# A change to a kernel

A Trainium2 kernel in raw Bass. Each change is traced through the code before it is run; then its result is given, and at the end why.

## The inputs

From the reference program:

~~~python
D_MODEL = 1024
BATCH = 1
SEQ = 512
DEPTH = 2
GRID_W = 64
CTX_LEN = 256
MIX_WIDTH = D_MODEL
F_GROUPS = 4
F_CH = MIX_WIDTH // 2 // F_GROUPS
F_WIDTH = F_GROUPS * F_CH
H_DIFF = 4
DH = MIX_WIDTH // 2 // H_DIFF // 2
DV = 2 * DH
QK_WIDTH = H_DIFF * 2 * DH
ATT_WIDTH = H_DIFF * DV
F0 = 0
Q0 = F0 + F_WIDTH
K0 = Q0 + QK_WIDTH
V0 = K0 + QK_WIDTH
G0 = V0 + ATT_WIDTH
EVEN_IN = G0 + MIX_WIDTH
CONV_WIDTH = MIX_WIDTH
CONV_K = 3
ODD_IN = 4 * CONV_WIDTH
N_EVEN = (DEPTH + 1) // 2
N_ODD = DEPTH // 2
ROPE_BASE = 10000.0
Q_BLOCK = 128
EPS = 1e-6
ATTN_SCALE = DH ** -0.5
HEAD_DIM = 64
A_HEADS = 8
A_KV = 2
B_HEADS = 8
B_KV = 2
C_HEADS = 16
D_FF = 2816
WINDOW = 128
NA_KH = 8
NA_KW = 16
ROPE_THETA = 10000.0
EVEN_IN_2 = (A_HEADS + 2 * A_KV + B_HEADS + 2 * B_KV) * HEAD_DIM
EVEN_OUT = (A_HEADS + B_HEADS) * HEAD_DIM
ODD_IN_2 = 3 * C_HEADS * HEAD_DIM
ODD_OUT = C_HEADS * HEAD_DIM
NEG_INF = -1e30
_drawn_inputs = setup_inputs
def setup_inputs(seed=0):
    out = dict(first_inputs(seed))
    for name, value in second_inputs(seed + 1).items():
        if name != "x":
            out[name + "_2"] = value
    return out
def setup_inputs(seed=0):
    import zlib
    import numpy as np
    out = dict(_drawn_inputs(seed))
    spreads = {}
    factors = {'even_q_norm': 8.0,
     'even_k_norm': 8.0,
     'even_lambda_q1': 8.0,
     'even_subln': 6.927,
     'mix_norm_2': 2.692,
     'a_q_norm_2': 8.0,
     'a_k_norm_2': 8.0,
     'b_sink_2': 64.0,
     'c_rel_bias_2': 7.107}
    for name, (base, spread) in spreads.items():
        noise = np.random.default_rng([zlib.crc32(name.encode()), seed]).standard_normal(out[name].shape)
        drawn = base * np.exp(spread * noise) if base else spread * noise
        out[name] = __import__('jax').numpy.asarray(drawn.astype(out[name].dtype))
    for name, factor in factors.items():
        out[name] = (out[name] * factor).astype(out[name].dtype)
    return out
~~~

## The kernel

This version passes the check below. Parts that the changes do not touch are left out, as marked.

~~~python
import math
from contextlib import ExitStack
import concourse.bass as bass
from concourse import mybir
import numpy as np
P = 128
F32 = mybir.dt.float32
F32R = mybir.dt.float32r
ALU = mybir.AluOpType
ACT = mybir.ActivationFunctionType
AX = mybir.AxisListType
D = 1024
TOK = 512
CTX = 256
KEYS = TOK + CTX
DH = 64
# ... lines 17 to 21 left out
KT = D // P
# ... lines 23 to 25 left out
SPLIT = 2
EPS = 1e-6
LN_EXP = "natural_log_exp_and_others"
LAM_INIT = 0.8 - 0.6 * math.exp(-0.3 * 0)
# ... lines 30 to 34 left out
RAW0, SPL0 = {}, {}
# ... lines 36 to 42 left out
VEC = {}
# ... lines 44 to 47 left out
    VEC[_name] = _c
    _c += _n
NVEC = _c
SCALE = DH ** -0.5
CALLS = []
# ... lines 53 to 65 left out
    return sum(1 for x in CALLS[:c] if (x[2] is not None if what == "norm" else x[4]))
# ... lines 67 to 69 left out
def build(nc, wstream, vecs, lams, xt, ctxt, cmat, rope, dft, wmask, nmask, nbias, out):
    with ExitStack() as ctx:
# ... lines 72 to 80 left out
        vec = sb("vec", [P, NVEC])
        mat = sb("mat", [P, 5, P])
        rt = sb("rt", [P, 4, TOK])
        tb = sb("tb", [P, 8, TOK])
        nb = sb("nb", [P, 5, TOK])
        par = sb("par", [P, 120])
        tiny = sb("tiny", [P, 64])
        still = sb("still", [P, 4])
        c_win = sb("c_win", [P, KT, 40])
        pb = ctx.enter_context(nc.psum_tensor("pb", [P, 8, 512], F32))
        ident, ones, bones, rot_axial, rot_1d = (mat[:, i, :] for i in range(5))
# ... lines 92 to 95 left out
        def vcol(name, i=0):
            return vec[:, VEC[name] + i:VEC[name] + i + 1]
# ... lines 98 to 105 left out
        PTA = [[area(3072 * b + 1536 * s, 6, 2 * P) for s in range(2)] for b in range(2)]
        YA = [area(6144 + 4096 * s, KT, TOK) for s in range(2)]
        H = [area(4096 * s, KT, TOK) for s in range(2)]
# ... lines 109 to 120 left out
        O_P = [tb[:, :, :].rearrange("p a b -> p (a b)")[:, 3 * P * i:3 * P * (i + 1)] for i in range(10)]
        def bias_buffer(hp):
            if hp % 2:
                return nb[:, 0:2, :].rearrange("p a b -> p (a b)")[:, 0:6 * P]
            return rt[:, 2:4, :].rearrange("p a b -> p (a b)")[:, 2 * P:8 * P]
# ... lines 126 to 131 stand in the diff
        C_BANKS = (4, 5)
        CT_BANKS = (2, 3, 6)
        P_ROWS = ((5, 3), (0, 1), (2, 4), (6, 7))
        SINK = 3 * P
        def late(v):
# ... lines 137 to 144 left out
        W = (w_hi, w_lo)
        s_raw = [sem(f"raw_loaded{i}") for i in range(RAW)]
        s_hi, s_half = sem("w_hi_split"), sem("w_hi_half_split")
# ... lines 148 to 151 left out
        s_ev = sem("banks_evacuated")
        s_ld = {n: sem("loaded_" + n) for n in ("vec", "mat", "x", "ctx", "rope", "dft", "dftc", "x2", "wmask", "lams",
# ... lines 154 to 157 left out
        s_par = sem("params_ready")
# ... lines 159 to 168 left out
        s_row = sem("modulation_rows")
        s_turned = sem("modulation_turned")
        s_czero = sem("c_windows_zeroed")
        s_cwin = sem("c_window_written")
        s_fold = sem("fold_matrix_written")
# ... lines 174 to 180 stand in the diff
        ft = {n: sem("ffn_" + n) for n in ("s", "a", "ahi", "alo")}
        NORMS = ["n0", "n0c", "n1", "n2", "n3", "n4", "n5", "n6", "n7", "n8"]
        ns = {n: sem(f"norm_{n}") for n in ("sq", "acc", "ss", "ln", "rs", "t", "hi", "lo")}
        s_out = sem("stored")
        TILE0, tiles = {}, 0
        for name, n in [("gate_in", 8), ("fourier", 4), ("k", 4), ("q", 4), ("v", 4), ("even_out", 8),
# ... lines 187 to 191 left out
        FFN_X = {"ffn0": "n2", "ffn1": "n4", "ffn2": "n5", "ffn3": "n7"}
        FFN_NEXT = {"ffn0": "n3", "ffn1": "n5", "ffn2": "n6", "ffn3": "n8"}
        FFN_NUM = {"ffn0": 0, "ffn1": 1, "ffn2": 2, "ffn3": 3}
# ... lines 195 to 211 left out
        def _(sp):
# ... lines 213 to 221 left out
            for n, (seg, groups) in enumerate(SEGMENTS):
# ... lines 223 to 232 left out
                elif groups > RAW:
                    with sp.Fori(1, groups // RAW) as t:
# ... lines 235 to 238 left out
        def _(pool):
            pool.memset(still[:, :], 0.0).then_inc(s_still, 1)
            pool.wait_ge(s_still, 1)
            def split(g, n, t=0, guard=True):
                j = n % RAW
                pool.wait_ge(s_raw[j], t * 16 + 16 * (g // RAW + 1))
                if guard:
                    pool.wait_ge(s_group, t * RAW + (n - SPLIT + 1))
                pool.tensor_tensor(still[:, 0:1], still[:, 1:2], still[:, 2:3], ALU.add)
                pool.tensor_scalar(w_hi[:, n % SPLIT, :], raw[:, j, :], 1.0, 1.0, ALU.mult, ALU.mult)\
                    .then_inc(s_hi, 1)
                pool.wait_ge(s_hi, t * RAW + (n + 1))
# ... lines 251 to 257 stand in the diff
                pool.tensor_tensor(still[:, 0:1], still[:, 1:2], still[:, 2:3], ALU.add)
# ... lines 259 to 265 stand in the diff
                ins = pool.tensor_tensor(w_lo[:, n % SPLIT, cols], raw[:, j, cols], w_hi[:, n % SPLIT, cols].bitcast(F32),
                                         ALU.subtract)
                if half == 1:
                    ins.then_inc(s_split, 1)
            def sinks(w):
# ... lines 271 to 274 left out
                for side in range(2):
                    h = 4 * side + (w % 16) // 4
                    pool.tensor_tensor(tb[:, P_ROWS[w % 4][side], SINK:SINK + 1], vcol("sink", h), still[:, 1:2],
                                       ALU.add).then_inc(bt["sink"], 1)
            def bias_mask(w):
# ... lines 280 to 286 left out
                for side in range(2):
                    b0 = 3 * P * side + first
                    pool.tensor_tensor(O_P[2 * (w % 5) + side][:, 0:n], bias_buffer(hp)[:, b0:b0 + n],
                                       masks[:, at_mask:at_mask + n], ALU.add).then_inc(ct["bm"], 1)
            for seg, groups in SEGMENTS:
                if seg.startswith("ada"):
# ... lines 293 to 304 stand in the diff
                    for i in range(groups):
                        split(g0 + i, n0 + i)
                        if 2 <= i < 6:
                            half = E_VP[(i - 2) // 2][i % 2]
                            pool.memset(half.rearrange("p s k c -> p (s k c)").bitcast(F32), 0.0).then_inc(s_zero, 1)
                    continue
                if seg == "even2_out":
# ... lines 312 to 318 stand in the diff
                        pool.wait_ge(bt["r"], w + 1)
                        for side in range(2):
                            p = tb[:, P_ROWS[w % 4][side], (0 if w < 16 else SINK - n):(n if w < 16 else SINK)]
                            pool.tensor_scalar(p, p, tiny[:, 40 + 2 * (w % 4) + side:41 + 2 * (w % 4) + side], 1.0,
                                               ALU.mult, ALU.mult).then_inc(bt["p"], 1)
                    for i in range(2, groups):
                        split(g0 + i, n0 + i)
                    continue
                if seg == "odd2_qk":
                    pool.wait_ge(s_ld["nmask"], 16)
                    pool.wait_ge(ns["lo"], norm0("n6", "lo") + KT)
                    for i in range(3):
                        split(g0 + i, n0 + i)
                    for w in range(32):
                        bias_mask(w)
                        i = 3 if w == 0 else (w + 7) // 2
                        if (w == 0 or w % 2 == 1) and i < groups:
# ... lines 336 to 344 left out
        def _(pe):
            def arrived(n, t=0):
                pe.wait_ge(s_split, t + (n + 1))
            def bank_free(tile_no, t=0):
                if not (isinstance(t, int) and tile_no + t < 4):
                    pe.wait_ge(s_ev, t + (tile_no - 3))
# ... lines 351 to 400 left out
            def ada_pair(u):
                for i in (2 * u, 2 * u + 1):
                    g = RAW0["ada1"] + i
                    pe.wait_ge(s_raw[g % RAW], 16 * (g // RAW + 1))
                    q = i // 4
                    for kk in range(2):
                        k, c = 2 * (i % 4) + kk, 2 * (i % 2) + kk
                        mm = pe.matmul(pb[32 * c:32 * c + 32, 0, :], c_win[:, k, 7 - q:39 - q],
                                       raw[:, g % RAW, kk * TOK:(kk + 1) * TOK], start=(i < 2),
                                       stop=(i >= COUNT["ada1"] - 2))
                    mm.then_inc(s_ada, 1)
            def fold_rows(src, bank):
                for q in range(4):
                    mm = pe.matmul(pb[:, bank, 8 * q:8 * q + 8], src[:, q * P:(q + 1) * P], fold, start=True, stop=True)
                mm.then_inc(s_turned, 1)
# ... lines 416 to 465 left out
            for m in range(4):
# ... lines 467 to 470 left out
                pe.wait_ge(s_ev, TILE0["k"] + m - 1 if m >= 2 else TILE0["k"])
# ... lines 472 to 492 left out
            pe.wait_ge(s_ev, TILE0["v"])
# ... lines 494 to 520 left out
            def turn_a(u):
                pe.wait_ge(at["p"], u + 1)
                for half in range(2):
                    if u >= 1:
                        pe.wait_ge(at["lo"], 2 * (u - 1) + half + 1)
                    elif half == 0:
                        pe.wait_ge(s_ev, TILE0["even_out"])
                    for c in range(3):
                        k = 3 * half + c
                        mm = pe.transpose(pb[:, 2 + half, c * P:(c + 1) * P], pbuf(u)[:, k * P:(k + 1) * P], ident)
                    mm.then_inc(at["t"], 1)
            def values_a(p, part):
                h, t0 = p // 2, 2 * (p % 2) * P
                if part == 0:
                    pe.wait_ge(at["lo"], 4 * p + 4)
                    if p % 2 == 0 and h >= 1:
                        pe.wait_ge(at["ob"], h)
                for k in range(3 * part, 3 * part + 3):
                    for i, (a, b) in enumerate(PASSES):
                        mm = pe.matmul(pb[:, 1, t0:t0 + 2 * P], VA[a][:, k, h * P:(h + 1) * P], PTA[p % 2][b][:, k, :],
                                       start=(k == 0 and i == 0), stop=(k == 5 and i == 2))
# ... lines 542 to 597 stand in the diff
                bank_free(TILE0["odd_in"] + j)
                group(j, SPL0["odd_in"] + j, lambda b, k: H[b][:, k, :])
            with pe.Fori(1, 8) as t:
                for j in range(4):
                    bank_free(TILE0["odd_in"] + j, t * 4)
                    group(j, SPL0["odd_in"] + j, lambda b, k: H[b][:, k, :], None, t * 4)
            for m in range(8):
                bank_free(TILE0["odd_out"] + m)
                group(m % 4, SPL0["odd_out"] + m, lambda b, k: YO[b][:, k, :],
                      (lambda k: pe.wait_ge(ht["ylo"], k + 1)) if m == 0 else None)
            def ffn(name):
                n0, t0, norm, i = SPL0[name], TILE0[name], FFN_X[name], FFN_NUM[name]
                for j in range(4):
                    bank_free(t0 + j)
                    group(j, n0 + j, lambda b, k: H[b][:, k, :], h_ready(norm) if j == 0 else None,
# ... lines 613 to 636 left out
            def turn_v(i):
                pe.wait_ge(s_ev, TILE0["even2"] + 11 + i)
# ... lines 639 to 643 left out
            def scores_b(w):
# ... lines 645 to 647 left out
                elif w >= 18:
                    pe.wait_ge(bt["mx"], w - 1)
                lo, hi = (0, 4) if g == 0 else (chunks_of(j)[0], chunks_of(j)[-1] + 1)
# ... lines 651 to 673 left out
            def values_b(half, side):
                head = half // 2
# ... lines 676 to 742 left out
            def scores_c(w):
# ... lines 744 to 747 left out
                lo, hi = chunks_of(j)[0], chunks_of(j)[-1] + 1
# ... lines 749 to 809 left out
        def _(act):
# ... lines 811 to 832 left out
            eps_col = tiny[:, 0:1]
# ... lines 834 to 845 left out
            act.wait_ge(ns["ss"], norm0("n0", "ss") + 1)
# ... lines 847 to 853 left out
            act.activation(tb[0:8, 2, :], pb[0:8, 0, :], ACT.Copy).then_inc(s_row, 1)
# ... lines 855 to 860 left out
            act.dma_start(nb[:, 0, 0:256], dft[:, 4096:4352]).then_inc(s_ld["dftc"], 16)
            act.dma_start(tb[:, :, :].rearrange("p a b -> p (a b)"), dft[:, 0:4096]).then_inc(s_ld["dft"], 16)
            for m in range(8):
                act.wait_ge(s_group, SPL0["gate_in"] + m + 1)
                act.activation(x[:, m, :], pb[:, m % 4, :], ACT.Silu).then_inc(s_ev, 1)
                if m == 3:
                    act.wait_ge(s_ld["dftc"], 16)
                    act.activation(DFTC[0], nb[:, 0, 0:256], ACT.Copy).then_inc(s_dft_hi, 1)
# ... lines 869 to 873 left out
            for m in range(6):
                if m < 4:
# ... lines 876 to 878 left out
                    act.activation(FU[m % 2][0], pb[:, m % 4, :], ACT.Copy).then_inc(s_fu_hi, 1)
                if 1 <= m < 5:
                    g = m - 1
                    for half in range(2):
# ... lines 883 to 885 left out
                        act.activation(FAB[g % 2][0][:, 2 * half:2 * half + 2, :].rearrange("p a b -> p (a b)"),
                                       pb[:, 4 + half, :], ACT.Copy).then_inc(s_fab_hi, 1)
            def qk_square(c, bank):
                n = CALLS[c][5]
                act.activation(sq[n != TOK][:, 0:n], pb[:, bank, 0:n], ACT.Square).then_inc(s_qsq, 1)
            def qk_rest(c, dst):
                _, _, gain, _, roped, n = CALLS[c]
                if gain is not None:
# ... lines 894 to 897 left out
                    act.activation(nb[:, 4, 0:n], sd[:, 0:n], ACT.Exp, scale=-0.5).then_inc(s_qrs, 1)
                act.wait_ge(s_qm, c + 1)
                act.activation(dst, tb[:, 4, 0:n], ACT.Copy).then_inc(s_qhi, 1)
            act.wait_ge(s_f2, 4)
            act.dma_start(tb[:, 7, 0:256], lams).then_inc(s_ld["lams"], 16)
            for m in range(4):
# ... lines 904 to 907 left out
                qk_rest(2 * m + 1, KA[0][:, m, TOK:KEYS])
            for m in range(4):
                act.wait_ge(s_group, SPL0["q"] + m + 1)
                qk_square(8 + m, m % 4)
                qk_rest(8 + m, QA[0][:, m, :])
# ... lines 913 to 933 stand in the diff
                    h = (u - 10) // 4
# ... lines 935 to 958 stand in the diff
            act.dma_start(x[:, :, :], xt).then_inc(s_ld["x2"], 16)
            def next_norm(norm, m, evacuated):
                act.wait_ge(s_ev, evacuated)
                if norm in LATER:
                    gain, i = LATER[norm]
                    scale = vec[:, VEC[gain] + i + m:VEC[gain] + i + m + 1] if isinstance(m, int) else \
                        vec[:, bass.ds(m + (VEC[gain] + i), 1)]
                    act.activation(tile(H[0], m), xtile(m), ACT.Copy, scale=scale).then_inc(ns["hi"], 1)
# ... lines 967 to 971 left out
            def hi_tiles(norm, shift=None, permute=False):
                for k in range(KT):
# ... lines 974 to 977 left out
                    if shift is None:
                        act.activation(dst, src, ACT.Copy).then_inc(ns["hi"], 1)
                    else:
                        act.activation(dst, src, ACT.Identity, bias=par[:, shift + k:shift + k + 1])\
                            .then_inc(ns["hi"], 1)
            tail("n1", TILE0["even_out"])
            hi_tiles("n1", 56)
            with act.Fori(0, 8) as t:
                act.wait_ge(s_group, t * 4 + (SPL0["odd_in"] + 4))
                act.activation(tb[:, 3, :], pb[:, 3, :], ACT.Silu).then_inc(ht["s"], 1)
                act.wait_ge(s_ev, t * 4 + (TILE0["odd_in"] + 4))
                act.activation(tile(YO[0], t), tb[:, 6, :], ACT.Copy).then_inc(ht["yhi"], 1)
            act.preload_act_table_set(LN_EXP)
            tail("n2", TILE0["odd_out"])
            def ffn(name):
                t0, i, nxt = TILE0[name], FFN_NUM[name], FFN_NEXT[name]
                with act.Fori(0, JT // 2) as t:
                    for j in range(2):
                        act.wait_ge(s_ev, t * 4 + (t0 + 2 * j + 1))
# ... lines 997 to 1024 left out
            for w in range(32 + 6):
                for s in half_side(w - 1):
                    if s % 4 == 3:
                        head = s // 4
                        act.wait_ge(bt["o"], 2 * head + 2)
# ... lines 1030 to 1041 left out
                if w < 32:
# ... lines 1043 to 1051 left out
                    for side in range(2):
                        p, col = tb[:, P_ROWS[w % 4][side], (0 if g == 0 else SINK - n):(n if g == 0 else SINK + 1)], \
                            2 * (w % 4) + side
                        act.activation(p, pb[:, S_BANKS[w % 2][side], 0:n] if g == 0 else p, ACT.Exp,
                                       bias=tiny[:, 8 + col:9 + col], accum_out=tiny[:, 16 + col:17 + col])\
# ... lines 1057 to 1085 left out
            for w in range(32 + 5):
# ... lines 1087 to 1114 left out
                if w < 32:
                    hp, j = divmod(w, 4)
                    act.wait_ge(ct["mx"], w + 1)
                    for side in range(2):
                        p, col = O_P[2 * (w % 5) + side][:, 0:P * len(chunks_of(j))], 2 * (w % 4) + side
                        act.activation(p, p, ACT.Exp, bias=tiny[:, 8 + col:9 + col],
                                       accum_out=tiny[:, 16 + col:17 + col]).then_inc(ct["e"], 1)
# ... lines 1122 to 1130 left out
        def _(dve):
            chain = [0]
            def link(ins):
                chain[0] += 1
                ins.then_inc(s_dve, 1)
                dve.wait_ge(s_dve, chain[0])
# ... lines 1137 to 1154 left out
            def by_chunk(ap):
                return ap.rearrange("p (c q) -> p c q", q=4)
            both = pb[:, 4, 0:32].rearrange("p (q c w) -> p w c q", q=4, w=2)
            ada_b, norm_g = VEC["ada_b"], VEC["norm_g"]
            for which in range(2):
# ... lines 1160 to 1163 left out
                ins = dve.scalar_tensor_tensor(par[:, 16 + 8 * which:24 + 8 * which],
# ... lines 1165 to 1200 left out
            dve.tensor_tensor(DFTC[1], nb[:, 0, 0:256], DFTC[0].bitcast(F32), ALU.subtract).then_inc(s_dft_lo, 1)
# ... lines 1202 to 1205 left out
            for m in range(6):
                if m < 4:
                    dve.wait_ge(s_fu_hi, m + 1)
                    if m == 0:
                        dve.wait_ge(s_ev, TILE0["fourier"])
                    dve.tensor_tensor(FU[m % 2][1], pb[:, m % 4, :], FU[m % 2][0].bitcast(F32), ALU.subtract)\
                        .then_inc(s_ev, 1)
# ... lines 1213 to 1220 left out
                if m >= 2:
                    g = m - 2
                    dve.wait_ge(s_f2, g + 1)
                    dve.tensor_tensor(x[:, g, :], pb[:, 6, :], x[:, g, :], ALU.mult).then_inc(s_fo, 1)
            def qk_gain(c, bank):
                _, _, gain, scale, roped, n = CALLS[c]
                if gain is not None:
                    dve.wait_ge(s_qsq, calls_before(c, "norm") + 1)
                    scale = vcol(gain)
# ... lines 1230 to 1236 left out
                dve.scalar_tensor_tensor(tb[:, 1, :], pb[:, bank, :], scale, rt[:, 0 if gain is not None else 2, :],
                                         ALU.mult, ALU.mult).then_inc(s_ev, 1)
            def qk_done(c, evacuated, hi, lo):
                _, _, gain, scale, roped, n = CALLS[c]
                dve.wait_ge(s_qcx if n == CTX else s_ev, evacuated)
                last = tb[:, 0 if n == TOK else 5, 0:n]
                if roped:
# ... lines 1244 to 1246 left out
                    if gain is not None:
                        link(dve.tensor_tensor(tb[:, 3, :], tb[:, 1, :], tb[:, 2, :], ALU.add))
# ... lines 1249 to 1251 left out
                if gain is not None:
                    dve.wait_ge(s_qrs, 2 * calls_before(c, "norm") + 2)
                    dve.scalar_tensor_tensor(tb[:, 4, 0:n], last, scale, nb[:, 4, 0:n], ALU.mult, ALU.mult)\
                        .then_inc(s_qm, 1)
                else:
                    dve.tensor_tensor(tb[:, 4, 0:n], tb[:, 1, :], tb[:, 2, :], ALU.add).then_inc(s_qm, 1)
                dve.wait_ge(s_qhi, c + 1)
                dve.tensor_tensor(lo, tb[:, 4, 0:n], hi.bitcast(F32), ALU.subtract).then_inc(s_qlo, 1)
            for m in range(4):
                qk_gain(2 * m, m % 4)
                qk_gain(2 * m + 1, (m + 2) % 4)
                qk_done(2 * m, TILE0["k"] + m + 1, KA[0][:, m, 0:TOK], KA[1][:, m, 0:TOK])
                qk_done(2 * m + 1, m + 1, KA[0][:, m, TOK:KEYS], KA[1][:, m, TOK:KEYS])
# ... lines 1265 to 1306 stand in the diff
                    dve.tensor_tensor(YA[1][:, 4 + h, :], nb[:, 4, :], YA[0][:, 4 + h, :].bitcast(F32),
                                      ALU.subtract).then_inc(at["ylo"], 1)
                if 2 <= u < 18:
                    v = u - 2
                    for half in range(2):
                        cols = slice((v % 2) * P, (v % 2) * P + P)
                        dst = [PTA[v // 2 % 2][part][:, 3 * half:3 * half + 3, cols] for part in range(2)]
                        dve.wait_ge(at["hi"], 2 * v + half + 1)
# ... lines 1315 to 1325 stand in the diff
                                      ALU.subtract).then_inc(at["ylo"], 1)
# ... lines 1327 to 1339 stand in the diff
                    xm, src = by_column(xm), col_order(src)
                dve.scalar_tensor_tensor(xm, src, scale, xm, ALU.mult, ALU.add).then_inc(s_ev, 1)
            def tail(norm, seg, groups_per_tile, group0, tile0, scale, permute=False, bank0=0):
                for m in range(8):
                    dve.wait_ge(s_group, group0 + groups_per_tile * (m + 1))
                    if m == 0 and seg == "even_out":
                        dve.wait_ge(s_ld["x2"], 16)
                    update(norm, m, bank0 + m % 4, scale(m), permute)
                    if norm in LATER:
                        gain, i = LATER[norm]
                        dve.wait_ge(ns["hi"], norm0(norm, "hi") + m + 1)
                        dve.wait_ge(s_ev, tile0 + m + 1)
                        dve.scalar_tensor_tensor(H[1][:, m, :], x[:, m, :], vcol(gain, i + m),
                                                 H[0][:, m, :].bitcast(F32), ALU.mult, ALU.subtract)\
                            .then_inc(ns["lo"], 1)
                    norm_add(norm, m)
            def norm_tiles(norm, scale, shift=None, permute=False):
                dve.wait_ge(ns["rs"], norm0(norm, "rs") + 1)
                for k in range(KT + 1):
                    if k < KT:
                        norm_now(norm, k, x[:, k, :], rstd, scale(k), tb[:, k % 2, :])
                    if k >= 1:
                        q = k - 1
                        lo, hi, t_in = H[1][:, q, :], H[0][:, q, :].bitcast(F32), tb[:, q % 2, :]
                        if permute:
                            lo, hi, t_in = col_order(lo), col_order(hi), by_column(t_in)
# ... lines 1366 to 1373 left out
            with dve.Fori(0, 8) as t:
# ... lines 1375 to 1379 left out
                n0, t0 = SPL0["odd_in"], TILE0["odd_in"]
                dve.wait_ge(s_group, t * 4 + (n0 + 1))
                dve.tensor_copy(tb[:, 0, :], pb[:, 0, :]).then_inc(s_ev, 1)
                dve.wait_ge(s_group, t * 4 + (n0 + 2))
                dve.wait_ge(s_ev, t * 4 + (t0 + 1))
                dve.tensor_tensor(padded[:, 1:TOK + 1], tb[:, 0, :], pb[:, 1, :], ALU.mult).then_inc(s_ev, 1)
                dve.wait_ge(s_ev, t * 4 + (t0 + 2))
# ... lines 1387 to 1391 left out
                dve.wait_ge(s_group, t * 4 + (n0 + 3))
                dve.tensor_tensor(tb[:, 2, :], tb[:, 1, :], pb[:, 2, :], ALU.mult).then_inc(s_ev, 1)
                dve.wait_ge(ht["s"], t + 1)
                dve.wait_ge(s_ev, t * 4 + (t0 + 3))
                dve.tensor_tensor(tb[:, 6, :], tb[:, 2, :], tb[:, 3, :], ALU.mult).then_inc(s_ev, 1)
                dve.wait_ge(ht["yhi"], t + 1)
                dve.tensor_tensor(tile(YO[1], t), tb[:, 6, :], tile(YO[0], t).bitcast(F32), ALU.subtract)\
                    .then_inc(ht["ylo"], 1)
            chain[0] += 8 * LINKS
            tail("n2", "odd_out", 1, SPL0["odd_out"], TILE0["odd_out"], lambda m: par[:, 72 + m:73 + m])
            def ffn(name):
                n0, t0, i = SPL0[name], TILE0[name], FFN_NUM[name]
                dve.wait_ge(ns["rs"], norm0(FFN_X[name], "rs") + 1)
                with dve.Fori(0, JT // 2) as t:
                    for j in range(2):
                        dve.wait_ge(s_group, t * 4 + (n0 + 2 * j + 1))
                        dve.tensor_tensor(tb[:, j, :], pb[:, 2 * j, :], rstd, ALU.mult).then_inc(s_ev, 1)
                        dve.wait_ge(s_group, t * 4 + (n0 + 2 * j + 2))
# ... lines 1410 to 1450 left out
            for w in range(32 + 6):
# ... lines 1452 to 1482 left out
                for s in half_side(w - 1):
                    if s % 4 == 3:
                        head = s // 4
# ... lines 1486 to 1557 left out
def constants():
    f = np.float32
    ident, ones = np.eye(P, dtype=f), np.ones((P, P), f)
    head = np.kron(np.eye(2, dtype=f), np.ones((DH, DH), f))
# ... lines 1562 to 1571 left out
    half = DH // 2
# ... lines 1573 to 1672 left out
~~~

## The check

Each version is built for the chip and then run in the instruction-level simulator with its race detector on. The run must end, and the outputs must be finite and agree with the reference within bounds. A version can fail by a data race, a semaphore race, a deadlock, NaN or inf, wrong values, a read of memory that it has not written, or a refusal by the build. The simulator fills memory that was never written with NaN and refuses most reads of bytes that still belong to an earlier tile. The race detector takes semaphore waits and drains, with what follows from them, as order. Queue order serves between TensorE's matmuls and transposes, except in the row-tile case below; on another engine it does not order a compute instruction's write after an earlier compute instruction's read, whatever the distance. It also counts as data races, when nothing orders them, two engines on one PSUM bank and 32-partition quadrant, reads included; two matmuls from different row tiles of one tiling mode into one bank and quadrant; and two Pool instructions in which different Q7 cores both read or both write the same 16 partitions, the cores being counted from each operand's start partition. A wait on an engine's compute instruction covers its earlier compute instructions. Most reads of SBUF or PSUM bytes last written under another tensor's name are refused, padding included.

## Change 1, to the kernel above

~~~diff
--- before.py
+++ after.py
@@ -126,6 +126,9 @@
         def pbuf(u):
             return tb[:, 3 * (u % 2):3 * (u % 2) + 3, :].rearrange("p a b -> p (a b)")
         fold = tiny[:, 56:64]
+        ADA_PAIRS = (2, 2, 2, 2, 1, 1, 1, 1, 1, 1, 1, 1)
+        def sum0(u):
+            return tiny[:, 32 + u:33 + u]
         C_WIN = tb[:, 3, 0:KT * 14].rearrange("p (k c) -> p k c", k=KT)
         S_BANKS = ((0, 1), (4, 5))
         T_BANKS = (3, 6, 7)
@@ -174,7 +177,7 @@
         s_zero = sem("band_corners_zeroed")
         s_lam = sem("lambda_exp")
         at = {n: sem("attn_" + n) for n in ("s", "mx", "e", "r", "p0", "p", "t", "hi", "lo", "o", "ob", "osq", "oss",
-                                            "oln", "ors", "y", "yhi", "ylo")}
+                                            "oln", "ors", "y", "yhi", "ylo", "dg", "oad")}
         bt = {n: sem("attn2_" + n) for n in ("s", "mx", "e", "sink", "r", "p", "t", "hi", "lo", "o", "yhi", "ylo")}
         ct = {n: sem("attn3_" + n) for n in ("s", "mx", "e", "p", "t", "hi", "lo", "o", "yhi", "ylo", "qk_hi", "bm", "r")}
         ht = {n: sem("conv_" + n) for n in ("s", "yhi", "ylo")}
@@ -251,7 +254,7 @@
                 pool.tensor_tensor(w_lo[:, n % SPLIT, :], raw[:, j, :], w_hi[:, n % SPLIT, :].bitcast(F32),
                                    ALU.subtract).then_inc(s_split, 1)
             masks = rt[:, 0:3, :].rearrange("p a b -> p (a b)")
-            def split_half(g, n, half):
+            def split_half(g, n, half, nth):
                 j, cols = n % RAW, slice(half * TOK, (half + 1) * TOK)
                 pool.wait_ge(s_raw[j], 16 * (g // RAW + 1))
                 pool.wait_ge(s_group, n - SPLIT + 1)
@@ -259,7 +262,7 @@
                 ins = pool.tensor_scalar(w_hi[:, n % SPLIT, cols], raw[:, j, cols], 1.0, 1.0, ALU.mult, ALU.mult)
                 if half == 0:
                     ins.then_inc(s_half, 1)
-                    pool.wait_ge(s_half, 1)
+                    pool.wait_ge(s_half, nth)
                 else:
                     ins.then_inc(s_hi, 1)
                     pool.wait_ge(s_hi, n + 1)
@@ -293,12 +296,26 @@
                     continue
                 g0, n0 = RAW0[seg], SPL0[seg]
                 if seg == "even_out":
+                    pool.wait_ge(s_lam, 4)
                     for u in range(16):
-                        p = pbuf(u)[:, 0:KEYS]
-                        pool.wait_ge(at["r"], u + 1)
-                        pool.tensor_scalar(p, p, tiny[:, 24 + 2 * (u % 2):25 + 2 * (u % 2)], 1.0, ALU.mult, ALU.mult)\
-                            .then_inc(at["p0"], 1)
-                    for i in range(groups):
+                        p0, p1 = pbuf(u)[:, 0:KEYS], pbuf(u)[:, KEYS:2 * KEYS]
+                        inverse, weight = tiny[:, 24 + u % 2:25 + u % 2], tiny[:, 28 + u % 2:29 + u % 2]
+                        if u in (10, 13):
+                            split_half(g0, n0, (u - 10) // 3, 1)
+                        pool.wait_ge(at["r"], 2 * u + 1)
+                        pool.tensor_scalar(weight, inverse, sum0(u), tiny[:, 6:7], ALU.mult, ALU.mult)\
+                            .then_inc(at["r"], 1)
+                        pool.wait_ge(at["r"], 2 * u + 2)
+                        pool.tensor_scalar(p1, p1, weight, 1.0, ALU.mult, ALU.mult).then_inc(at["p0"], 1)
+                        pool.wait_ge(at["p0"], u + 1)
+                        pool.tensor_tensor(p0, p0, p1, ALU.add).then_inc(at["p"], 1)
+                        for h in ([u // 4 - 1] if u % 4 == 1 and u >= 5 else [3] if u == 15 else []):
+                            if h >= 1:
+                                pool.wait_ge(at["oad"], h)
+                            for t in range(4):
+                                pool.tensor_scalar(tb[:, 6, t * P:(t + 1) * P], ident, sum0(4 * h + t),
+                                                   sum0(4 * h + t), ALU.mult, ALU.mult).then_inc(at["dg"], 1)
+                    for i in range(1, groups):
                         split(g0 + i, n0 + i)
                     continue
                 if seg == "even2":
@@ -312,7 +329,7 @@
                     split(g0, n0)
                     for w in range(32):
                         if w in (5, 9):
-                            split_half(g0 + 1, n0 + 1, (w - 5) // 4)
+                            split_half(g0 + 1, n0 + 1, (w - 5) // 4, 2)
                         n = TOK if w < 16 else P * len(chunks_of(w % 4))
                         if 14 <= w < 30:
                             sinks(w + 2)
@@ -542,56 +559,59 @@
                 if part == 1:
                     mm.then_inc(at["o"], 1)
             def out_sums_a(h):
-                pe.wait_ge(at["osq"], h + 1)
+                pe.wait_ge(at["oad"], h + 1)
                 pe.wait_ge(at["lo"], min(8 * h + 13, 32))
                 pe.matmul(pb[:, 2, :], ones, nb[:, 1, :], start=True, stop=True).then_inc(at["oss"], 1)
-            def even_out_half(m, k0):
-                rhs = YA
-                for k in range(k0, k0 + 4):
+            def even_out_part(m, k0, k1):
+                if k0 == 0:
+                    if m >= 4:
+                        bank_free(TILE0["even_out"] + m)
+                    arrived(SPL0["even_out"] + m)
+                for k in range(k0, k1):
+                    pe.wait_ge(at["ylo"], k + 1)
                     for i, (a, b) in enumerate(PASSES):
                         n = SPL0["even_out"] + m
-                        mm = pe.matmul(pb[:, 4 + m % 4, :], W[a][:, n % SPLIT, k * P:(k + 1) * P], rhs[b][:, k, :],
+                        mm = pe.matmul(pb[:, 4 + m % 4, :], W[a][:, n % SPLIT, k * P:(k + 1) * P], YA[b][:, k, :],
                                        start=(k == 0 and i == 0), stop=(k == KT - 1 and i == 2))
-                if k0:
+                if k1 == KT:
                     mm.then_inc(s_group, 1)
             pe.wait_ge(s_vlo, 2)
             pe.wait_ge(s_qlo, 12)
             for u in range(21):
                 if u < 16:
                     scores_a(u)
+                if u == 17:
+                    pe.wait_ge(at["e"], 32)
+                    even_out_part(0, 0, 4)
                 if 2 <= u < 18:
                     if u >= 9 and u % 4 == 1:
                         pe.wait_ge(at["oln"], (u - 9) // 4 + 1)
                     turn_a(u - 2)
                 if u == 0:
-                    pe.wait_ge(s_ev, TILE0["even_out"])
+                    pe.wait_ge(s_ev, TILE0["even_out"] - 3)
                     pe.wait_ge(s_cwin, 1)
-                if u < 16:
-                    ada_pair(u)
+                if u < len(ADA_PAIRS):
+                    for i in range(ADA_PAIRS[u]):
+                        ada_pair(sum(ADA_PAIRS[:u]) + i)
+                if u == 18:
+                    even_out_part(0, 4, 6)
                 if 4 <= u < 20:
                     values_a((u - 4) // 2, u % 2)
+                if u == 14:
+                    pe.wait_ge(s_row, 2)
+                    pe.wait_ge(s_fold, 1)
+                    fold_rows(tb[:, 7, :], 0)
+                if u == 19:
+                    even_out_part(0, 6, 7)
                 if u >= 8 and u % 4 == 0:
                     if u == 20:
-                        pe.wait_ge(s_row, 2)
-                        pe.wait_ge(s_fold, 1)
-                        fold_rows(tb[:, 7, :], 3)
-                        pe.wait_ge(at["e"], 32)
-                        for m in range(2):
-                            arrived(SPL0["even_out"] + m)
-                        pe.wait_ge(at["ylo"], 4)
-                        even_out_half(0, 0)
+                        even_out_part(1, 0, 1)
                     out_sums_a((u - 8) // 4)
-            even_out_half(1, 0)
-            for k in range(4, KT):
-                pe.wait_ge(at["ylo"], k + 1)
-            even_out_half(0, 4)
-            even_out_half(1, 4)
+            even_out_part(1, 1, 3)
+            even_out_part(0, 7, KT)
+            even_out_part(1, 3, KT)
             for m in range(2, 8):
-                if m >= 4:
-                    bank_free(TILE0["even_out"] + m)
-                arrived(SPL0["even_out"] + m)
-                even_out_half(m, 0)
-                even_out_half(m, 4)
+                even_out_part(m, 0, KT)
             sum_squares("n1")
             two_groups(TILE0["odd_in"], SPL0["odd_in"], lambda b, k: H[b][:, k, :], h_ready("n1"))
             for j in (2, 3):
@@ -913,21 +933,23 @@
             for t in (4, 5, 0, 1, 2, 3):
                 act.wait_ge(s_group, SPL0["v"] + 4)
                 act.activation(VA[0][:, t, :], pb[:, t, :], ACT.Copy).then_inc(s_vhi, 1)
-            act.wait_ge(s_lam, 2)
-            act.activation(tiny[:, 4:6], tiny[:, 2:4], ACT.Exp).then_inc(s_lam, 1)
+            def turned_hi(v, half):
+                act.wait_ge(at["t"], 2 * v + half + 1)
+                act.activation(PTA[v // 2 % 2][0][:, 3 * half:3 * half + 3, (v % 2) * P:(v % 2) * P + P],
+                               pb[:, 2 + half, 0:3 * P].rearrange("p (a b) -> p a b", a=3),
+                               ACT.Copy).then_inc(at["hi"], 1)
             for u in range(23):
-                if u == 17:
+                if u == 13:
                     act.wait_ge(s_ada, COUNT["ada0"] + COUNT["ada1"])
                     act.activation(tb[:, 7, :], pb[:, 0, :], ACT.Copy).then_inc(s_row, 1)
                 if u >= 8 and u % 4 == 0 and u < 21:
                     h = (u - 8) // 4
-                    act.wait_ge(at["ob"], h + 1)
-                    act.activation(nb[:, 1, :], nb[:, 0, :], ACT.Square).then_inc(at["osq"], 1)
+                    act.wait_ge(at["o"], 2 * h + 2)
+                    act.activation(nb[:, 1, :], pb[:, 1, :], ACT.Square).then_inc(at["osq"], 1)
                 if u >= 9 and u % 4 == 1:
                     h = (u - 9) // 4
                     act.wait_ge(at["oss"], h + 1)
-                    act.activation(nb[:, 2, :], pb[:, 2, :], ACT.Ln, scale=1.0 / P, bias=eps_col)\
-                        .then_inc(at["oln"], 1)
+                    act.activation(nb[:, 2, :], pb[:, 2, :], ACT.Ln, scale=1.0 / P).then_inc(at["oln"], 1)
                     act.wait_ge(at["oln"], h + 1)
                     act.activation(nb[:, 3, :], nb[:, 2, :], ACT.Exp, scale=-0.5).then_inc(at["ors"], 1)
                 if u >= 10 and u % 4 == 2:
@@ -935,24 +957,24 @@
                     act.wait_ge(at["y"], h + 1)
                     act.activation(YA[0][:, 4 + h, :], nb[:, 4, :], ACT.Copy).then_inc(at["yhi"], 1)
                 if 2 <= u < 18:
-                    v = u - 2
-                    if v % 2 == 0 and v >= 4:
-                        act.wait_ge(at["o"], v // 2 - 1)
-                    for half in range(2):
-                        act.wait_ge(at["t"], 2 * v + half + 1)
-                        act.activation(PTA[v // 2 % 2][0][:, 3 * half:3 * half + 3, (v % 2) * P:(v % 2) * P + P],
-                                       pb[:, 2 + half, 0:3 * P].rearrange("p (a b) -> p a b", a=3),
-                                       ACT.Copy).then_inc(at["hi"], 1)
+                    if u % 2 == 0 and u >= 6:
+                        act.wait_ge(at["o"], u // 2 - 2)
+                    turned_hi(u - 2, 0)
                 if u < 16:
-                    act.wait_ge(at["mx"], u + 1)
                     if u >= 2:
                         act.wait_ge(at["t"], 2 * (u - 2) + 2)
                     for m in range(2):
+                        act.wait_ge(at["mx"], 2 * u + m + 1)
                         act.activation(pbuf(u)[:, m * KEYS:(m + 1) * KEYS],
                                        pb[:, 4 + 2 * m:6 + 2 * m, :].rearrange("p a b -> p (a b)")[:, 0:KEYS],
                                        ACT.Exp, bias=tiny[:, 16 + 2 * (u % 2) + m:17 + 2 * (u % 2) + m],
-                                       accum_out=tiny[:, 20 + 2 * (u % 2) + m:21 + 2 * (u % 2) + m])\
+                                       accum_out=sum0(u) if m == 0 else tiny[:, 20 + u % 2:21 + u % 2])\
                             .then_inc(at["e"], 1)
+                if 2 <= u < 18:
+                    turned_hi(u - 2, 1)
+                if u == 0:
+                    act.wait_ge(s_lam, 2)
+                    act.activation(tiny[:, 4:6], tiny[:, 2:4], ACT.Exp).then_inc(s_lam, 1)
                 if 1 <= u < 5:
                     act.activation(YA[0][:, u - 1, :], x[:, u - 1, :], ACT.Copy).then_inc(at["yhi"], 1)
             act.wait_ge(at["ylo"], 8)
@@ -1265,42 +1287,56 @@
             for m in range(4):
                 qk_gain(8 + m, m % 4)
                 qk_done(8 + m, TILE0["q"] + m + 1, QA[0][:, m, :], QA[1][:, m, :])
-            for n, t in enumerate((4, 5, 0, 1, 2, 3)):
+            def v_part_lo(n):
+                t = (4, 5, 0, 1, 2, 3)[n]
                 dve.wait_ge(s_vhi, n + 1)
                 dve.tensor_tensor(VA[1][:, t, :], pb[:, t, :], VA[0][:, t, :].bitcast(F32), ALU.subtract)\
                     .then_inc(s_ev if t < 4 else s_vlo, 1)
-            for i in range(2):
-                if i == 0:
+            def gated(h):
+                dve.wait_ge(at["osq"], h + 1)
+                dve.scalar_tensor_tensor(nb[:, 4, :], pb[:, 1, :], vcol("subln"), x[:, 4 + h, :], ALU.mult,
+                                         ALU.mult).then_inc(at["ob"], 1)
+            def eps_added(h):
+                dve.wait_ge(at["osq"], h + 1)
+                dve.wait_ge(at["dg"], 4 * h + 4)
+                dve.scalar_tensor_tensor(nb[:, 1, :], tb[:, 6, :], P * EPS, nb[:, 1, :], ALU.mult, ALU.add)\
+                    .then_inc(at["oad"], 1)
+            for n in range(3):
+                v_part_lo(n)
+            for u in range(23):
+                head = (u - 8) // 4 if u >= 8 and u % 4 == 0 and u < 21 else None
+                if head is not None and head < 3:
+                    gated(head)
+                if u < 16:
+                    for m in range(2):
+                        dve.wait_ge(at["s"], 2 * u + m + 1)
+                        if u >= 2:
+                            dve.wait_ge(at["e"], 2 * (u - 2) + 2)
+                        dve.tensor_reduce(tiny[:, 16 + 2 * (u % 2) + m:17 + 2 * (u % 2) + m],
+                                          pb[:, 4 + 2 * m:6 + 2 * m, :].rearrange("p a b -> p (a b)")[:, 0:KEYS],
+                                          AX.X, ALU.max, negate=True).then_inc(at["mx"], 1)
+                if u == 0:
+                    for n in range(3, 6):
+                        v_part_lo(n)
                     dve.wait_ge(s_ld["lams"], 16)
-                a = 128 * i
-                dve.tensor_tensor_reduce(tb[:, 7, 256 + 64 * i:320 + 64 * i], tb[:, 7, a:a + 64], tb[:, 7, a + 64:a + 128],
-                                         1.0, 0.0, ALU.mult, ALU.add, tiny[:, 2 + i:3 + i]).then_inc(s_lam, 1)
-            dve.wait_ge(s_lam, 3)
-            link(dve.tensor_tensor(tiny[:, 6:7], tiny[:, 5:6], tiny[:, 4:5], ALU.subtract))
-            link(dve.tensor_scalar(tiny[:, 6:7], tiny[:, 6:7], -LAM_INIT, None, ALU.add))
-            for u in range(23):
-                if u >= 8 and u % 4 == 0 and u < 21:
-                    h = (u - 8) // 4
-                    dve.wait_ge(at["o"], 2 * h + 2)
-                    dve.tensor_copy(nb[:, 0, :], pb[:, 1, :]).then_inc(at["ob"], 1)
-                if u < 16:
-                    dve.wait_ge(at["s"], 2 * u + 2)
-                    dve.tensor_reduce(tiny[:, 16 + 2 * (u % 2):18 + 2 * (u % 2)],
-                                      pb[:, 4:8, :].rearrange("p (m b) c -> p m (b c)", m=2)[:, :, 0:KEYS],
-                                      AX.X, ALU.max, negate=True).then_inc(at["mx"], 1)
+                    for i in range(2):
+                        a = 128 * i
+                        dve.tensor_tensor_reduce(tb[:, 7, 256 + 64 * i:320 + 64 * i], tb[:, 7, a:a + 64],
+                                                 tb[:, 7, a + 64:a + 128], 1.0, 0.0, ALU.mult, ALU.add,
+                                                 tiny[:, 2 + i:3 + i]).then_inc(s_lam, 1)
+                    dve.wait_ge(s_lam, 3)
+                    link(dve.tensor_tensor(tiny[:, 6:7], tiny[:, 5:6], tiny[:, 4:5], ALU.subtract))
+                    dve.tensor_scalar(tiny[:, 6:7], tiny[:, 6:7], -LAM_INIT, None, ALU.add).then_inc(s_lam, 1)
+                if head is not None:
+                    eps_added(head)
+                    if head == 3:
+                        gated(head)
                 if u >= 9 and u % 4 == 1:
                     h = (u - 9) // 4
                     dve.wait_ge(at["ors"], h + 1)
-                    link(dve.scalar_tensor_tensor(nb[:, 1, :], nb[:, 0, :], vcol("subln"), nb[:, 3, :],
-                                                  ALU.mult, ALU.mult))
-                    dve.scalar_tensor_tensor(nb[:, 4, :], nb[:, 1, :], 1.0 - LAM_INIT, x[:, 4 + h, :], ALU.mult,
+                    dve.wait_ge(at["ob"], h + 1)
+                    dve.scalar_tensor_tensor(nb[:, 4, :], nb[:, 4, :], 1.0 - LAM_INIT, nb[:, 3, :], ALU.mult,
                                              ALU.mult).then_inc(at["y"], 1)
-                if 1 <= u < 17:
-                    v = u - 1
-                    p = pbuf(v)
-                    dve.wait_ge(at["p0"], v + 1)
-                    dve.scalar_tensor_tensor(p[:, 0:KEYS], p[:, KEYS:2 * KEYS], tiny[:, 28 + v % 2:29 + v % 2],
-                                             p[:, 0:KEYS], ALU.mult, ALU.add).then_inc(at["p"], 1)
                 if u >= 10 and u % 4 == 2:
                     h = (u - 10) // 4
                     dve.wait_ge(at["yhi"], 4 + h + 1)
@@ -1315,11 +1351,8 @@
                         dve.tensor_tensor(dst[1], pb[:, 2 + half, 0:3 * P].rearrange("p (a b) -> p a b", a=3),
                                           dst[0].bitcast(F32), ALU.subtract).then_inc(at["lo"], 1)
                 if u < 16:
-                    b, c = 20 + 2 * (u % 2), 24 + 2 * (u % 2)
                     dve.wait_ge(at["e"], 2 * u + 2)
-                    link(dve.reciprocal(tiny[:, c:c + 2], tiny[:, b:b + 2]))
-                    dve.tensor_tensor(tiny[:, 28 + u % 2:29 + u % 2], tiny[:, c + 1:c + 2], tiny[:, 6:7], ALU.mult)\
-                        .then_inc(at["r"], 1)
+                    dve.reciprocal(tiny[:, 24 + u % 2:25 + u % 2], tiny[:, 20 + u % 2:21 + u % 2]).then_inc(at["r"], 1)
                 if 2 <= u < 6:
                     dve.wait_ge(at["yhi"], u - 1)
                     dve.tensor_tensor(YA[1][:, u - 2, :], x[:, u - 2, :], YA[0][:, u - 2, :].bitcast(F32),
@@ -1327,13 +1360,15 @@
                 if u == 6:
                     dve.tensor_reduce(fold, ident.rearrange("p (c q) -> p q c", c=4)[:, 0:8, :], AX.X, ALU.add)\
                         .then_inc(s_fold, 1)
-            dve.wait_ge(s_turned, 2)
-            link(dve.tensor_tensor(by_chunk(par[:, 48:80]), pb[:, 3, 0:32].rearrange("p (q c) -> p c q", q=4),
-                                   by_chunk(vec[:, ada_b + 16:ada_b + 48]), ALU.add))
-            dve.scalar_tensor_tensor(par[:, 64:72], par[:, 64:72], 1.0,
-                                     vec[:, VEC["norm_g"] + 8:VEC["norm_g"] + 16], ALU.add, ALU.mult)\
-                .then_inc(s_par, 1)
-            dve.wait_ge(s_par, 2)
+                if u == 16:
+                    dve.wait_ge(s_turned, 2)
+                    link(dve.tensor_tensor(by_chunk(par[:, 48:80]),
+                                           pb[:, 0, 0:32].rearrange("p (q c) -> p c q", q=4),
+                                           by_chunk(vec[:, ada_b + 16:ada_b + 48]), ALU.add))
+                    dve.scalar_tensor_tensor(par[:, 64:72], par[:, 64:72], 1.0,
+                                             vec[:, VEC["norm_g"] + 8:VEC["norm_g"] + 16], ALU.add, ALU.mult)\
+                        .then_inc(s_par, 1)
+                    dve.wait_ge(s_par, 2)
             def update(norm, m, bank, scale, permute=False):
                 xm, src = xtile(m), pb[:, bank, :]
                 if permute:
~~~

### Trace

1. The diff, hunk by hunk.
- Helpers: `ADA_PAIRS` (sum 16) and `sum0(u)` = tiny column 32+u.
- Semaphores: `at["dg"]` and `at["oad"]` are added.
- Pool `split_half`: new argument `nth` for the `s_half` wait (1 in even_out, 2 in the later segment).
- Pool even_out: computes `weight` in tiny 28+u%2, scales p1, adds p0+p1, writes diagonals to tb row 6, and splits tile 0 in halves at u=10 and 13. `at["r"]` is now raised here as well.
- PE: `out_sums_a` waits on `oad`; even_out runs in parts; `ada_pair` is rescheduled; `fold_rows` moves to bank 0 at u=14.
- ACT: `turned_hi` halves, Square from PSUM bank 1, per-map Exp, a moved lambda Exp, and Ln without bias.
- DVE: `v_part_lo`, `gated` (nb row 4), `eps_added` (nb row 1), per-map max, a moved lambda, one-column reciprocal raising `at["r"]`, and modulation at u=16.

2. Helper columns and `split_half`. `sum0` covers tiny 32 to 47; the other columns printed for this phase are 2 to 7, 16 to 25, 28, 29 and `fold` at 56 to 63, so nothing overlaps. `s_half` reaches 1 in even_out and 2 later, and only Pool raises it in the printed lines. Each wait has a single source, so this closes. `for i in range(1, groups)` correctly skips the tile already split.

3. `s_lam`. DVE raises it to 2 with two `tensor_tensor_reduce`; ACT has `act.wait_ge(s_lam, 2)` and raises it to 3; DVE has `dve.wait_ge(s_lam, 3)` and raises it to 4; Pool waits 4. Three engines touch it, but each raise is behind the previous one. This closes, and it shows one way to order a shared counter.

4. `at["r"]`. DVE: `dve.reciprocal(...).then_inc(at["r"], 1)` once per u. Pool: `pool.wait_ge(at["r"], 2 * u + 1)`, then the weight instruction `.then_inc(at["r"], 1)`, then `pool.wait_ge(at["r"], 2 * u + 2)`, then p1 is scaled with `weight`.
- Trip u=0: reciprocal 0 makes the count 1; Pool passes its wait for 1 and issues weight 0, whose completion should make it 2.
- Can anything else make it 2? Reciprocal 1 also raises the semaphore by one. If it finishes while weight 0 is queued or running, the count is 2 and Pool's second wait passes before weight 0 has landed.

5. Is reciprocal u+1 ordered behind weight u? The DVE waits before it in trip u+1 are:
- `at["s"]` and `at["e"]` up to 2u for the maxima.
- The low parts with v=u-1, waiting `at["hi"]` 2v+half+1. That goes back through `at["t"]` to `turn_a(u-1)`, which has `pe.wait_ge(at["p"], u + 1)` with its own argument, here the value u. So it reaches the Pool add of trip u-1, not weight u.
- `at["e"]` 2u+4. ACT Exp u+1 waits on `at["mx"]` and on `at["t"]` 2(u-1)+2, again trip u-1.
- In some trips `osq`, `dg`, `ors`, `ob`, `yhi`, which belong to earlier heads.

For u=0, trip 1 has no low parts, and its Exp has no `at["t"]` wait, so the printed chain never passes through weight 0. The body of `scores_a` is left out and unchanged; no printed line makes it follow weight u.

6. Does the first wait of each trip have the same fault? 2u+1 needs u weights (Pool has finished only those) and u+1 reciprocals, if reciprocals cannot run further ahead. With reciprocal u+1 early, trip u+1 begins at 2u+3 once weight u has also landed; weight u+1 cannot precede it. The first wait is sound in trips where DVE is at most one ahead. Step 5 shows it is at most one: reciprocal u+2 lies behind `turn_a(u)`, hence `at["p"]` u+1. The fault is confined to the wait for 2u+2.

7. Middle trip u=10. Pool first runs `split_half`, which may hold it on `s_raw`, while DVE goes on to reciprocal 11 once Exp 11 is finished. The count can then be 22 before weight 10 is even issued. Pool then passes the wait for 21, issues weight 10 and passes the wait for 22 at once. The p1 scaling may then read tiny 28 before it is written. The GPSIMD page of the Trainium skill says consecutive Pool instructions are no barrier between cores; queue order is not credited as order by the check either. Last trip u=15: there is no reciprocal 16, so that one wait is clean.

8. Head tail. `gated(h)` reads bank 1 after `osq`, and `values_a` for the next head waits `at["ob"]` h, so bank 1 is protected. `eps_added` reads tb row 6 after `dg` 4h+4, and Pool rewrites it only after `oad` h. Numerically the ones matmul adds P·EPS·sum² and Ln scales by 1/P, giving EPS·sum²; this compensates for leaving out the first softmax division. That closes.

9. nb row 4 on DVE. The `ylo` subtraction of head h reads it at u=10+4h, and `gated(h+1)` rewrites it. For h=0, DVE trip 11 waits `at["hi"]` for v=9, behind `turn_a(9)`, which waits on `at["lo"]` of v=8, issued after that `ylo`; ordered. For h=2 the read is at u=18 and `gated(3)` writes at u=20. The only waits between are `osq` 4 (through `at["o"]` 8, raised by PE before `even_out_part(0, 6, 7)` waits `ylo` 7) and `dg` 16. Neither covers the read. The check does not let DVE queue order stand between a read and a later write, so this is a second fault, a data race late in the loop.

10. Other places. `fold_rows` into bank 0 follows `s_row` 2, after ACT's copy of that bank, and DVE reads it after `s_turned` 2. `ADA_PAIRS` issues all 16 pairs by u=11, before ACT's wait at u=13. `turned_hi` half 0 precedes Exp u, and Exp waits `at["t"]` 2(u-2)+2, which needs only earlier work; no cycle appears.

11. Weighing. Two faults stand: the `at["r"]` wait for 2u+2, which either weight u or reciprocal u+1 can meet, from the first trip on; and the nb row 4 rewrite at u=20. The first is met much earlier and holds as an ordering gap on every schedule. The forecast is a semaphore race on `at["r"]`.

Verdict before the run: it fails with a semaphore race (chance of passing: 5 in 100).

### Result

The version failed with a semaphore race.

~~~text
SemaphoreRace: DVE (I-12108) increments semaphore 157:attn_r from 2 to 3 and is not ordered after Pool (I-851)'s wait for it >= 2, which can be met by Pool (I-849) (incremented it to 2) and also by this update: on hardware the wait may pass after either.
~~~

## Trying a fix

Step 4 found it: Pool I-849 is weight 0, I-851 its wait for 2, DVE I-12108 likely reciprocal 1. Weights need a Pool-only count; `at["p0"]` supplies one without another semaphore. Step 9's `nb` row 4 gap needs a wait on `at["ylo"]` inside `gated`.

~~~diff
--- before.py
+++ after.py
@@ -303,10 +303,10 @@
                         if u in (10, 13):
                             split_half(g0, n0, (u - 10) // 3, 1)
-                        pool.wait_ge(at["r"], 2 * u + 1)
+                        pool.wait_ge(at["r"], u + 1)
                         pool.tensor_scalar(weight, inverse, sum0(u), tiny[:, 6:7], ALU.mult, ALU.mult)\
-                            .then_inc(at["r"], 1)
-                        pool.wait_ge(at["r"], 2 * u + 2)
+                            .then_inc(at["p0"], 1)
+                        pool.wait_ge(at["p0"], 2 * u + 1)
                         pool.tensor_scalar(p1, p1, weight, 1.0, ALU.mult, ALU.mult).then_inc(at["p0"], 1)
-                        pool.wait_ge(at["p0"], u + 1)
+                        pool.wait_ge(at["p0"], 2 * u + 2)
                         pool.tensor_tensor(p0, p0, p1, ALU.add).then_inc(at["p"], 1)
                         for h in ([u // 4 - 1] if u % 4 == 1 and u >= 5 else [3] if u == 15 else []):
@@ -1295,4 +1295,5 @@
             def gated(h):
                 dve.wait_ge(at["osq"], h + 1)
+                dve.wait_ge(at["ylo"], 4 + h)
                 dve.scalar_tensor_tensor(nb[:, 4, :], pb[:, 1, :], vcol("subln"), x[:, 4 + h, :], ALU.mult,
                                          ALU.mult).then_inc(at["ob"], 1)
~~~

`at["r"]` is now raised only by the reciprocals, and `at["p0"]` only by Pool, which waits for each value before the next raise. The `at["ylo"]` wait names 4 + h subtractions already issued on the same queue, so it cannot deadlock and it orders the rewrite of `nb` row 4. The remaining risk is a left-out use of `at["p0"]` or `at["mx"]`, or another reuse race that the first message hid. A pass is likelier than not. Chance of passing: 77 in 100.

The patched version passed the check.

The pass confirms that the counts close and shows no further fault; it was not run on a chip. The patch cures the fault: `at["r"]` is DVE's and `at["p0"]` Pool's. Both Pool waits stay, and the change is kept whole. The `at["ylo"]` wait was not tested alone. The trace's step 9 finds the gap at `gated(3)` and an existing order at `gated(1)`; it does not trace `gated(0)` and `gated(2)`.

## Why change 1 failed

The rule, as the message applies it: an increment that a wait did not count must be ordered after the wait, or after the increments that the wait counted. Reciprocal u+1 has neither order with weight u on the printed lines. Before the change DVE alone raised `at["r"]`, and Pool waited only for `u + 1`, so no other engine's increment could stand in for the one meant.

On a chip the wait may pass early, as the message says. Whether the scaling would read a stale weight is unclear (not run): both instructions cover the same partitions, so each Q7 core reads its own weights, and the GPSIMD page's warning concerns a different core's writes.

The trace in hindsight. The forecast was right. Steps 4 and 5 decided it.

Step 2, "2 to 7, 16 to 25", is wrong: the slices end at `tiny[:, 6:7]`, so the first range is 2 to 6, and 22 and 23 are no longer written in the new loop; the conclusion holds.

Step 7 rests its stale read on "no barrier between cores", but weight and p1 share partitions, so the page does not establish it.

Step 5 noted that `scores_a` is left out; the result settles that doubt for the reported pair.

Step 9's second race was never reported by a run; the patched version adds `dve.wait_ge(at["ylo"], 4 + h)`, which orders the rewrite of nb row 4. No run had the `at["r"]` repair without that wait, so the race is read from the code and not shown by a message.

To carry over. When a change makes a second engine raise an existing semaphore, check for each wait that every increment it did not count, from either engine, is ordered after the wait or after the increments that it counted; where one is not, add that order or let each engine raise a semaphore of its own.
